# A change to a kernel

A Trainium2 kernel in Tile. Each change is traced through the code before it is run; then its result is given, and at the end why.

## The inputs

From the reference program:

~~~python
D_MODEL = 1024
BATCH = 1
SEQ = 512
DEPTH = 1
DEC_BATCH = 8
DEC_SEQ = 1
PAST_LEN = 2048
PAGE_SIZE = 128
SSM_WIDTH = D_MODEL
SSM_GROUP = 16
SSM_GROUPS = SSM_WIDTH // SSM_GROUP
SSM_STATE = 64
SSM_CHUNK = 128
DT_MIN = 0.001
DT_MAX = 0.1
HEAD_DIM = 64
HEADS_PER_GROUP = 4
DIL_WINDOWS = (128, 512, 2048)
DIL_RATES = (1, 4, 16)
N_DIL_GROUPS = 3
ATTN_HEADS = N_DIL_GROUPS * HEADS_PER_GROUP
ATTN_WIDTH = ATTN_HEADS * HEAD_DIM
SLOT_WIDTH = HEADS_PER_GROUP * HEAD_DIM
Q_BLOCK = 128
ALIBI_MAX_EXP = 8.0
D_FF = 2816
RMS_EPS = 1e-6
IN_WIDTH = SSM_WIDTH + 3 * ATTN_WIDTH + 2 * D_MODEL
kernel_name = "hybrid_s5_dilated_attn_macaron_step"
F32 = jnp.float32
~~~

The reference program's inputs, by name, type and shape:

~~~text
x_prompt: float32 [1, 512, 1024]
x_sample: float32 [8, 1, 1024]
state_ssm_re: float32 [1, 8, 64, 64]
state_ssm_im: float32 [1, 8, 64, 64]
cache_kv_w128: float32 [1, 8, 128, 2, 4, 64]
cache_kv_w512: float32 [1, 8, 512, 2, 4, 64]
cache_kv_w2048: float32 [1, 8, 2048, 2, 4, 64]
ffn1_norm: float32 [1, 1024]
ffn1_w_gate: float32 [1, 1024, 2816]
ffn1_w_up: float32 [1, 1024, 2816]
ffn1_w_down: float32 [1, 2816, 1024]
mix_norm: float32 [1, 1024]
w_in: float32 [1, 1024, 5376]
ssm_lambda_re: float32 [1, 64, 64]
ssm_lambda_im: float32 [1, 64, 64]
ssm_b_re: float32 [1, 64, 64, 16]
ssm_b_im: float32 [1, 64, 64, 16]
ssm_c_re: float32 [1, 64, 16, 64]
ssm_c_im: float32 [1, 64, 16, 64]
ssm_d: float32 [1, 1024]
ssm_log_dt: float32 [1, 64]
w_glu: float32 [1, 1024, 1024]
q_gain: float32 [1, 64]
k_gain: float32 [1, 64]
w_proj_a: float32 [1, 1024, 1024]
w_proj_b: float32 [1, 256, 1024]
w_out: float32 [1, 1024, 1024]
ffn2_norm: float32 [1, 1024]
ffn2_w_gate: float32 [1, 1024, 2816]
ffn2_w_up: float32 [1, 1024, 2816]
ffn2_w_down: float32 [1, 2816, 1024]
~~~

## The kernel

This version passes the check below. Parts that the changes do not touch are left out, as marked.

~~~python
import math
from contextlib import ExitStack
import numpy as np
import concourse.bass as bass
import concourse.tile as tile
from concourse import mybir
from concourse.masks import make_identity
F32 = mybir.dt.float32
F32R = mybir.dt.float32r
I32 = mybir.dt.int32
AF = mybir.ActivationFunctionType
ALU = mybir.AluOpType
AX = mybir.AxisListType
PSUM = bass.MemoryType.PSUM
DRAM = bass.MemoryType.DRAM
D = 1024
DFF = 2816
NT = 520
H = 260
QW = 130
KB = 8
FB = 22
PARTS = ((0, 8), (8, 15), (15, 22))
NP = 32
CW = 144
NC = 136
LENS = (128, 512, 2048)
DILS = (1, 4, 16)
EPS = 1e-6
TCARGS = {"schedule_with_timeline_sim": True}
MAGIC = 12582912.0
K1 = 5
EARLY = 2
SC1, SC2 = 2, 3
NG1, NV = 9, 6
WIN_ORDER = (8, 9, *range(8), *range(10, 20), *range(26, 26 + NG1), *range(20, 26), *range(26 + NG1, 42))
WR, WS, AHEAD = 2, 6, 3
def build(tc, A):
    nc = tc.nc
    V, S, G, T = nc.vector, nc.scalar, nc.gpsimd, nc.tensor
    dma = nc.sync.dma_start
    put = nc.scalar.dma_start
    later = nc.gpsimd.dma_start
    ctx = ExitStack()
    def pool(stack, name, bufs=1, space=None):
        kw = {} if space is None else {"space": space}
        return stack.enter_context(tc.tile_pool(name=name, bufs=bufs, **kw))
    cp = pool(ctx, "cp")
    wp = pool(ctx, "wp")
    xp = pool(ctx, "xp")
    tp = pool(ctx, "tp")
    dp = pool(ctx, "dp", space=DRAM)
    s1p = pool(ctx, "s1p", bufs=2, space=PSUM)
    uD = dp.tile([KB, 128, 4, CW], F32, name="uD")
    xD = dp.tile([KB, 128, NT], F32, name="xD")
    gD = dp.tile([16, 128, NT], F32, name="gD")
    pD = dp.tile([128, NP, 2, 64], F32, name="pD")
    qD = dp.tile([128, NP, 3, 64], F32, name="qD")
    kD = dp.tile([16, 64, 112], F32, name="kD")
    yD = dp.tile([NP, 2, 16, 4, NC], F32, name="yD")
    tokD = dp.tile([3, 8, 768], F32, name="tokD")
    snD = dp.tile([8, 12], F32, name="snD")
    pnD = dp.tile([32, 3], F32, name="pnD")
    state = {"big": None, "copy": None}
    def col(name, shape, ap):
        t = cp.tile(shape, F32, name=name)
        dma(t, ap)
        return t
    def cache_moves():
        for g in (2, 1, 0):
            n = (LENS[g] - 1) * 512
            for b in range(8):
                src = A[f"kv{g}"][b].rearrange("w f -> (w f)")[512:]
                dst = A[f"okv{g}"][b].rearrange("w f -> (w f)")[0:n]
                rows = 512 if g == 2 else 128
                w = n // rows
                src = src.rearrange("(a w) -> a w", w=w)
                dst = dst.rearrange("(a w) -> a w", w=w)
                for a in range(0, rows, 128):
                    yield dst[a:a + 128], src[a:a + 128]
    copies = cache_moves()
    def move_rows(t):
        mv = next(copies, None)
        if mv is not None:
            pace = tp.tile([1, 2], F32, name="pace", tag="pace", bufs=2)
            ins = G.tensor_copy(pace[0:1, 0:1], t[0:1, 0:1])
            with tc.issue_after(ins.ins):
                G.dma_start(mv[0], mv[1])
# ... lines 89 to 106 left out
    class Ring:
        def __init__(self, tiles):
            self.tiles, self.i = tiles, 0
        def next(self):
            t = self.tiles[self.i % len(self.tiles)]
            self.i += 1
            return t
    stream, ahead = units(), []
    raws = Ring([wp.tile([128, 1024], F32, name=f"wr{i}") for i in range(WR)])
    whs = Ring([wp.tile([128, 512], F32R, name=f"wh{i}") for i in range(WS)])
    wls = Ring([wp.tile([128, 512], F32R, name=f"wl{i}") for i in range(WS)])
    def wfetch():
        ap = next(stream, None)
        if ap is None:
            return
        n = ap.shape[1]
        raw = raws.next()
        dma(raw[:, 0:n], ap)
        out = []
        for c in range(0, n, 512):
            w = min(512, n - c)
            h = whs.next()
            l = wls.next()
            S.activation(h[:, 0:w], raw[:, c:c + w], AF.Copy)
            V.tensor_tensor(l[:, 0:w], raw[:, c:c + w], h[:, 0:w], ALU.subtract)
            out.append((h, l))
        ahead.append(out)
    def wnext():
        while len(ahead) < AHEAD:
            n = len(ahead)
            wfetch()
            if len(ahead) == n:
                break
        return ahead.pop(0)
    def bigs(stack, name, n):
        p = pool(stack, name, space=PSUM)
        return Ring([p.tile([128, 2, 512], F32, name=f"{name}{i}") for i in range(n)])
    def big():
        return state["big"].next()
    def mark(i):
        tc.stamp_issue_order_token(i.ins, "products")
    def mm(ps, w, xs, k0=0, k1=None):
        n = len(xs)
        for k in range(k0, n if k1 is None else k1):
            xh, xl = xs[k]
            wh, wl = w[k // 4]
            c = slice(k % 4 * 128, (k % 4 + 1) * 128)
            for j, (a, b) in enumerate(((wh, xh), (wh, xl), (wl, xh))):
                for hf in range(2):
                    i = T.matmul(ps[:, hf, 0:H], lhsT=a[:, c], rhs=b[:, hf * H:(hf + 1) * H],
                                 start=k == 0 and j == 0, stop=k == n - 1 and j == 2)
                    mark(i)
    def two(t):
        return t.rearrange("p (a b) -> p a b", a=2)
    def pv(ps):
        return ps[:, :, 0:H]
    def tmp(tag, bufs=2):
        return tp.tile([128, NT], F32, name="t_" + tag, tag=tag, bufs=bufs)
    def rsqrt(y, v, t, q):
        V.tensor_scalar(t.bitcast(I32), v.bitcast(I32), 1, None, op0=ALU.logical_shift_right)
        V.tensor_scalar(y.bitcast(I32), t.bitcast(I32), -1.0, float(0x5F3759DF), op0=ALU.mult, op1=ALU.add)
        V.tensor_scalar(v, v, -0.5, None, op0=ALU.mult)
        for _ in range(3):
            V.tensor_tensor(q, y, y, ALU.mult)
            V.tensor_tensor(q, q, v, ALU.mult)
            V.scalar_tensor_tensor(y, q, 1.5, y, op0=ALU.add, op1=ALU.mult)
    class Norm:
        def __init__(self, wi):
            self.wi = wi
            self.xs = []
            self.sq = []
        def add(self, x, squares=True):
            m = len(self.xs)
            w = wn[:, self.wi * KB + m:self.wi * KB + m + 1]
            xh = xp.tile([128, NT], F32R, name="xh", tag="xh", bufs=KB)
            xl = xp.tile([128, NT], F32R, name="xl", tag="xl", bufs=KB)
            S.activation(xh, x, AF.Copy, scale=w)
            V.scalar_tensor_tensor(xl, x, w, xh, op0=ALU.mult, op1=ALU.subtract)
            self.xs.append((xh, xl))
            if squares:
                self.add_square(x)
        def add_square(self, x):
            if not self.sq:
                self.acc = tp.tile([128, NT], F32, name="acc", tag="acc", bufs=1)
                S.activation(self.acc, x, AF.Square)
            else:
                sq = tmp("sq")
                S.activation(sq, x, AF.Square)
                V.tensor_tensor(self.acc, self.acc, sq, ALU.add)
            self.sq.append(x)
        def finish(self, mark=lambda i: None):
            self.Q = tp.tile([128, QW], F32, name="Rq", tag="Rq", bufs=1)
            ps = s1p.tile([128, 512], F32, name="s1")
            for q in range(4):
                mark(T.matmul(ps[q * 32:q * 32 + 32, 0:QW], lhsT=ones[:, 0:32], rhs=self.acc[:, q * QW:(q + 1) * QW], start=True, stop=True))
            v, t, x = (tmp(n)[:, 0:QW] for n in "GST")
            V.tensor_scalar(v, ps[:, 0:QW], 1.0 / D, EPS, op0=ALU.mult, op1=ALU.add)
            rsqrt(self.Q, v, t, x)
            R = tp.tile([128, NT], F32, name="R", tag="R", bufs=1)
            for hf in range(2):
                ps = s1p.tile([128, 512], F32, name="s1")
                for q in range(2):
                    r = hf * 64 + q * 32
                    T.matmul(ps[:, q * QW:(q + 1) * QW], lhsT=ident[:, r:r + 1].broadcast_to([128, 128]), rhs=self.Q, start=True, stop=True)
                S.activation(R[:, hf * H:(hf + 1) * H], ps[:, 0:H], AF.Copy)
            return R
    def split(pool_, th, tl, src, bufs, scale=None):
        h = pool_.tile([128, NT], F32R, name=th, tag=th, bufs=bufs)
        l = pool_.tile([128, NT], F32R, name=tl, tag=tl, bufs=bufs)
        if scale is None:
            S.activation(h, src, AF.Copy)
            V.tensor_tensor(l, src, h, ALU.subtract)
        else:
            S.activation(h, src, AF.Copy, scale=scale)
            V.scalar_tensor_tensor(l, src, scale, h, op0=ALU.mult, op1=ALU.subtract)
        return h, l
    def ffn(pf, xs, R, X, last_x, filler, first=()):
        first = list(first)
        def product(tag, early):
            if first:
                ps = first.pop(0)
            else:
                ps = big()
                mm(ps, wnext(), xs)
            t = tmp(tag)
            if early:
                S.activation(two(t), pv(ps), AF.Copy)
                V.tensor_tensor(t, t, R, ALU.mult)
            else:
                V.tensor_tensor(two(t), pv(ps), two(R), ALU.mult)
            return t
        for pi, (m0, m1) in enumerate(PARTS):
            a = []
            for m in range(m0, m1):
# ... lines 241 to 245 left out
                a.append(split(pf, "ah", "al", u, 8))
                for _ in range(2 if m == m0 else 1):
                    move_rows(a[-1][0].bitcast(F32))
                if pi or m:
                    filler()
            for m in range(KB):
                pd = big()
                mm(pd, wnext(), a)
                V.scalar_tensor_tensor(two(X[m]), pv(pd), 0.5, two(X[m]), op0=ALU.mult, op1=ALU.add)
# ... lines 255 to 258 left out
    ffn1 = ExitStack()
    state["big"] = bigs(ffn1, "bigA", 3)
    pf = pool(ffn1, "pf")
    sb = pool(ffn1, "sb")
    wn = col("wn", [128, 3 * KB], A["norms"])
    X = [pf.tile([128, NT], F32, name="x", tag="x", bufs=KB) for m in range(KB)]
    wfetch()
    for m in range(KB):
        dma(X[m], A["xT"][m])
        if m in (1, 3):
            wfetch()
    ones = cp.tile([128, 128], F32, name="ones")
    V.memset(ones, 1.0)
    ident = cp.tile([128, 128], F32, name="ident")
# ... lines 273 to 279 left out
        for ps, w in zip(first, w2):
# ... lines 281 to 287 left out
    def ssm_build():
        t32 = lambda name: sb.tile([128, NP], F32, name=name)
# ... lines 290 to 292 left out
        for g2 in range(2):
            src = A["log_dt"]
            dma(ldt[g2 * 64:(g2 + 1) * 64], bass.AP(tensor=src.tensor, offset=src.offset + g2 * NP, ap=[[0, 64], [1, NP]]))
        bre, bim, cre, cim = (sb.tile([128, NP, 16], F32, name=n) for n in ("bre", "bim", "cre", "cim"))
        for t, n in ((bre, "b_re"), (bim, "b_im"), (cre, "c_re"), (cim, "c_im")):
            dma(t, A[n].rearrange("p (a b) -> p a b", b=16))
        zer = sb.tile([16, 48], F32, name="zer")
        G.memset(zer, 0.0)
        later(kD[:, :, 0:48], zer.unsqueeze(1).broadcast_to([16, 64, 48]))
        dg = sb.tile([16, 64, 16], F32, name="dg")
        dsk = sb.tile([16, 64], F32, name="dsk")
# ... lines 304 to 307 left out
        def exp(out, x):
            V.tensor_scalar(a, x, -87.0, 88.0, op0=ALU.max, op1=ALU.min)
            V.tensor_scalar(b, a, 1.4426950408889634, MAGIC, op0=ALU.mult, op1=ALU.add)
            V.tensor_scalar(b, b, -MAGIC, None, op0=ALU.add)
            V.scalar_tensor_tensor(a, b, -0.693359375, a, op0=ALU.mult, op1=ALU.add)
            V.scalar_tensor_tensor(a, b, 2.12194440054690583e-4, a, op0=ALU.mult, op1=ALU.add)
            V.tensor_scalar(c, a, 1.0 / 5040, None, op0=ALU.mult)
            for n in (720, 120, 24, 6, 2, 1):
                V.scalar_tensor_tensor(c, c, 1.0 / n, a, op0=ALU.add, op1=ALU.mult)
            V.tensor_scalar(e.bitcast(I32), b, 8388608.0, 127 * 8388608.0, op0=ALU.mult, op1=ALU.add)
            V.scalar_tensor_tensor(out, c, 1.0, e, op0=ALU.add, op1=ALU.mult)
# ... lines 319 to 339 left out
        for n in (11, 9, 7, 5, 3):
            s = -1.0 if (n // 2) % 2 else 1.0
            V.scalar_tensor_tensor(c, c, s / fac(n), a, op0=ALU.add, op1=ALU.mult)
        V.scalar_tensor_tensor(c, c, 1.0, th, op0=ALU.add, op1=ALU.mult)
        yield
        V.tensor_scalar(e, a, -1.0 / fac(14), None, op0=ALU.mult)
        for n in (12, 10, 8, 6, 4, 2):
            s = -1.0 if (n // 2) % 2 else 1.0
            V.scalar_tensor_tensor(e, e, s / fac(n), a, op0=ALU.add, op1=ALU.mult)
        wq = [sb.tile([128, NP, 5], F32, name=n) for n in ("wqr", "wqi")]
# ... lines 350 to 370 left out
        def cmul(orr, oi, ar, ai, br, bi, t1, t2):
            V.tensor_tensor(t1, ar, br, ALU.mult)
            V.tensor_tensor(t2, ai, bi, ALU.mult)
            V.tensor_tensor(orr, t1, t2, ALU.subtract)
            V.tensor_tensor(t1, ar, bi, ALU.mult)
            V.tensor_tensor(t2, ai, br, ALU.mult)
            V.tensor_tensor(oi, t1, t2, ALU.add)
# ... lines 378 to 381 left out
        for W in (W4, W32):
# ... lines 383 to 385 left out
            V.tensor_copy(W[1][:, 1], xi)
            if W is W4:
                for sq in (t32("w8r"), t32("w8i")), (t32("w16r"), t32("w16i")), (t32("w32r"), t32("w32i")):
                    cmul(*sq, xr, xi, xr, xi, a, b)
# ... lines 390 to 393 left out
        brr, bri = (sb.tile([128, NP, 16], F32, name=n) for n in ("brr", "bri"))
        t1 = sb.tile([128, 640], F32, name="st1")
        t2 = sb.tile([128, 640], F32, name="st2")
        v3 = lambda t: t[:, 0:512].rearrange("p (a b) -> p a b", b=16)
        bc = lambda t: t.unsqueeze(2).broadcast_to([128, NP, 16])
        cmul(brr, bri, bc(fr), bc(fi), bre, bim, v3(t1), v3(t2))
        yield
        pb = [sb.tile([128, 8, 2, 4, 16], F32, name=n) for n in ("pbr", "pbi")]
        qb = [sb.tile([128, 8, 2, 5, 16], F32, name=n) for n in ("qbr", "qbi")]
        for t in pb + qb:
            G.memset(t, 0.0)
        for qt in range(4):
# ... lines 406 to 408 left out
            def wrev(t):
                w = t[:, pr, 0:4]
                r = bass.AP(tensor=w.tensor, offset=w.offset + 3, ap=[list(w.ap[0]), list(w.ap[1]), [-1, 4], [0, 16]])
                return r
            bb = lambda t: t[:, pr].unsqueeze(2).broadcast_to([128, 8, 4, 16])
            for o, (x0, x1), op in ((pb[0], (brr, bri), ALU.subtract), (pb[1], (bri, brr), ALU.add)):
                V.tensor_tensor(t1v, wrev(wq[0]), bb(x0), ALU.mult)
                V.tensor_tensor(t2v, wrev(wq[1]), bb(x1), ALU.mult)
                for g2 in range(2):
                    r = slice(g2 * 64, g2 * 64 + 64)
                    V.tensor_tensor(o[r, :, g2], t1v[r], t2v[r], op)
                yield
            for ri in range(2):
                for hf in range(2):
                    ps = s1p.tile([128, 512], F32, name="s1")
# ... lines 424 to 426 left out
                    st = sb.tile([128, 512], F32, name="pst", bufs=2)
                    S.activation(st, ps, AF.Copy)
                    for g2 in range(2):
                        r = slice(g2 * 64, g2 * 64 + 64)
                        put(pD[r, qt * 8 + hf * 4:qt * 8 + hf * 4 + 4, ri], st[r].rearrange("p (a b) -> p a b", b=128)[:, :, r])
                yield
# ... lines 433 to 436 left out
            for o, (x0, x1), op in ((qb[0], (cre, cim), ALU.subtract), (qb[1], (cim, cre), ALU.add)):
                V.tensor_tensor(t1v, wb(wq[0]), cb(x0), ALU.mult)
                V.tensor_tensor(t2v, wb(wq[1]), cb(x1), ALU.mult)
                if op == ALU.add:
                    V.tensor_scalar(t1[:, 0:640], t1[:, 0:640], -1.0, None, op0=ALU.mult)
                    op = ALU.subtract
                for g2 in range(2):
                    r = slice(g2 * 64, g2 * 64 + 64)
                    V.tensor_tensor(o[r, :, g2], t1v[r], t2v[r], op)
                yield
            for ri in range(2):
                for g2 in range(2):
                    r = slice(g2 * 64, g2 * 64 + 64)
                    dma(qD[r, pr, ri], qb[ri][r, :, g2].rearrange("p a s c -> p a (s c)")[:, :, 16:80])
            for u in range(2):
                ps = s1p.tile([128, 512], F32, name="s1")
# ... lines 453 to 457 left out
                ks = sb.tile([16, 512], F32, name="ks", bufs=2)
                S.activation(ks, ps[0:16], AF.Copy)
                g0 = (qt * 8 + u * 4) * 2
                k0 = ks.rearrange("p (a b) -> p a b", b=64)[:, :, 0:16]
                V.tensor_tensor(k0, k0, dg[:, g0:g0 + 8], ALU.add)
                dma(kD[:, g0:g0 + 8, 48:112], ks.rearrange("p (a b) -> p a b", b=64))
            yield
        kv_ = kD.rearrange("c (a h) f -> c a h f", h=2)
        for g2 in range(2):
            for s in range(4):
                r0 = g2 * 64 + s * 16
                later(qD[r0:r0 + 16, :, 2], kv_[:, :, g2, (3 - s) * 16:(3 - s) * 16 + 64])
        yield
    W4, W32 = ([cp.tile([128, 2, NP], F32, name=f"{n}{i}") for i in range(2)] for n in ("W4", "W32"))
    A1 = cp.tile([128, 2, NP], F32, name="A1")
    building = ssm_build()
    def fill1():
        next(building, None)
    hold = {}
    def last1(m, x):
        if m == 0:
            hold["n"] = Norm(1)
        dma(xD[m], x)
        hold["n"].add(x)
    ffn(pf, n1.xs, R1, X, last1, fill1, first)
    for _ in building:
        pass
    ffn1.close()
    mid = ExitStack()
    bigB = ExitStack()
    state["big"] = bigs(bigB, "bigB", 2)
    sp = pool(bigB, "sp", bufs=1, space=PSUM)
    qkp = pool(mid, "qkp")
# ... lines 491 to 493 left out
    sel = atp.tile([128, 46], F32, name="sel")
    dma(sel, A["sel"])
    ss = sp.tile([128, 2, 512], F32, name="S2", tag="S2")
    qk = []
    def qk_block(b):
        ps = big()
        mm(ps, wnext(), n2.xs)
        t = qkp.tile([128, NT], F32, name="qk", tag="qk", bufs=12)
        S.activation(two(t), pv(ps), AF.Copy)
        qk.append(t)
        sq = tmp("sq")
        S.activation(sq, t, AF.Square)
        for q in range(4):
            T.matmul(ss[q * 32:q * 32 + 24, 0, 0:QW], lhsT=sel[:, 22 - 2 * b:46 - 2 * b], rhs=sq[:, q * QW:(q + 1) * QW],
                     start=b == 0, stop=b == 11)
    qk_block(0)
    qk_block(1)
    ssm = ExitStack()
    smp = pool(ssm, "smp")
    XS = smp.tile([128, 2, NP, 145], F32, name="XS")
    for ri, n in enumerate(("x0_re", "x0_im")):
        dma(XS[:, ri, :, 0:8], A[n].rearrange("p (a b) -> p a b", b=8))
    V.memset(XS[:, :, :, 8:9], 0.0)
    def uload(u):
        t = smp.tile([128, 4, CW], F32, name="ut", tag="ut", bufs=2)
        later(t, uD[u])
        return t
    mts = Ring([smp.tile([128, 12, 128], F32, name=f"mt{i}") for i in range(3)])
    for t in mts.tiles:
        G.memset(t[0:64, :, 64:128], 0.0)
        G.memset(t[64:128, :, 0:64], 0.0)
    def mload(ap, u, q):
        n = ap.shape[2]
        t = mts.next()
        for g2 in range(2):
            r = slice(g2 * 64, g2 * 64 + 64)
            q(t[r, 0:4 * n, r], ap[r, u * 4:u * 4 + 4].rearrange("p a n c -> p (a n) c"))
        return t
    def bank():
        return s1p.tile([128, 512], F32, name="s1")[:, 0:3 * NC].rearrange("p (a b) -> p a b", b=NC)
    def entry():
        for u in range(NP // 4):
            ut, mp = uload(u), mload(pD, u, dma)
            for a in range(4):
                if a % 2 == 0:
                    ps = big()
                for ri in range(2):
                    mark(T.matmul(ps[:, ri, a % 2 * NC:(a % 2 + 1) * NC], lhsT=mp[:, a * 2 + ri], rhs=ut[:, a, 8:CW], start=True, stop=True))
                if a % 2 == 1:
                    p = u * 4 + a - 1
                    src = ps[:, :, 0:2 * NC].rearrange("p r (a b) -> p r a b", b=NC)
                    S.activation(XS[:, 0, p:p + 2, 9:145], src[:, 0], AF.Copy)
                    V.tensor_copy(XS[:, 1, p:p + 2, 9:145], src[:, 1])
            yield
    entering = entry()
    us = Ring([atp.tile([128, 768], F32, name="us", tag="p", bufs=2)[:, 0:4 * CW].rearrange("p (s t) -> p s t", t=CW) for _ in range(2)])
    for t in us.tiles:
        G.memset(t, 0.0)
    for m in range(KB):
        ps = big()
        mm(ps, wnext(), n2.xs)
        u = us.next()
        for hf, c0, c1 in ((0, 0, 256), (0, 256, 260), (1, 260, 384), (1, 384, 512)):
            o = u[:, c0 // 128:(c1 + 127) // 128, 8 + c0 % 128:8 + (c1 - 1) % 128 + 1]
            src = ps[:, hf, c0 - hf * H:c1 - hf * H]
            r = R2[:, c0:c1]
            if c1 - c0 > 128:
                src, r = (x.rearrange("p (a b) -> p a b", b=128) for x in (src, r))
            else:
                o = o[:, 0]
            V.tensor_tensor(o, src, r, ALU.mult)
        for o in (u[:, 0, 0:8], u[:, 3, NC:CW]):
            V.tensor_tensor(o, ps[:, 1, 512 - H:520 - H], R2[:, 512:520], ALU.mult)
        for s in range(4):
            o = uD[m]
            dma(bass.AP(tensor=o.tensor, offset=o.offset + s * 16 * 4 * CW, ap=[[64 * 4 * CW, 2], [CW, 64], [1, CW]]), u[:, s])
        if m > 1:
            next(entering)
    def scan(p0):
        np_ = NP // 2
        pr = slice(p0, p0 + np_)
        sums = smp.tile([128, 2, np_, 16], F32, name="sums", tag="sums", bufs=1)
        def swap(x):
            return bass.AP(tensor=x.tensor, offset=x.offset + x.ap[1][0],
                           ap=[list(x.ap[0]), [-x.ap[1][0], 2]] + [list(d) for d in x.ap[2:]])
        def advance(out, W, x, add):
            n = 1 if len(x.shape) == 3 else x.shape[3]
            t1, t2 = (tmp(t)[:, 0:2 * np_ * n] for t in "ST")
            w = [c[:, :, pr] for c in W]
            if n == 1:
                t1, t2 = (t.rearrange("p (r a) -> p r a", r=2) for t in (t1, t2))
            else:
                w = [c.unsqueeze(3).broadcast_to([128, 2, np_, n]) for c in w]
                t1, t2 = (t.rearrange("p (r a b) -> p r a b", r=2, b=n) for t in (t1, t2))
            V.tensor_tensor(t1, w[0], x, ALU.mult)
            V.tensor_tensor(t2, w[1], swap(x), ALU.mult)
            V.tensor_tensor(t1, t1, t2, ALU.add)
            V.tensor_tensor(out, add, t1, ALU.add)
        def at(j):
            return XS[:, :, pr, 8 + j:8 + j + 121:8]
        for j in range(1, 8):
            advance(sums, W4, sums if j > 1 else at(1), at(1 + j))
            yield
        for b in range(16):
            advance(XS[:, :, pr, 16 + 8 * b], W32, XS[:, :, pr, 8 + 8 * b], sums[:, :, :, b])
            if b % 4 == 3:
                yield
        for j in range(7):
            advance(at(j + 1), W4, at(j), at(j + 1))
            yield
        x0 = [XS[:, ri, pr, 0:8] for ri in range(2)]
        xn = [XS[:, ri, pr, 137:145] for ri in range(2)]
        t = tmp("S")[:, 0:8 * np_].rearrange("p (a b) -> p a b", b=8)
        ab = lambda ri: A1[:, ri, pr].unsqueeze(2).broadcast_to([128, np_, 8])
        for o, a, b, op in ((0, 0, 0, ALU.add), (0, 1, 1, ALU.subtract), (1, 0, 1, ALU.add), (1, 1, 0, ALU.add)):
            V.tensor_tensor(t, ab(a), x0[b], ALU.mult)
            V.tensor_tensor(xn[o], xn[o], t, op)
        for ri in range(2):
            later(A["ostate"][ri][:, pr], XS[:, ri, pr, 136:145])
        yield
    def scans():
        yield from scan(0)
        yield from scan(NP // 2)
    scanning = scans()
    def fill2(n=1):
        for _ in range(n):
            next(scanning, None)
    for b in range(2, 12):
        qk_block(b)
        if b < 4:
            next(entering, None)
        fill2(SC1 if b > 2 else 0)
    rh = tp.tile([128, NT], F32R, name="rh", tag="acc", bufs=1)[0:24]
    rl = atp.tile([128, NT], F32R, name="rl", tag="d0", bufs=1)[0:24]
    nq = [atp.tile([128, 768], F32, name="nq", tag="p", bufs=2) for _ in range(2)]
    rv, rt, rq, rs = (nq[0][:, i * QW:(i + 1) * QW] for i in range(4))
    V.memset(rv, 1.0)
    for q in range(4):
        r = slice(q * 32, q * 32 + 24)
        V.scalar_tensor_tensor(rv[r], ss[r, 0, 0:QW], 1.0 / 64, n2.Q[r], op0=ALU.mult, op1=ALU.mult)
    V.tensor_tensor(rv, rv, n2.Q, ALU.mult)
    V.tensor_scalar(rv, rv, EPS, None, op0=ALU.add)
    rsqrt(rs, rv, rt, rq)
    V.tensor_tensor(rs, rs, n2.Q, ALU.mult)
    qh, ql = (nq[1][:, i * QW:(i + 1) * QW].bitcast(F32R) for i in range(2))
    S.activation(qh, rs, AF.Copy)
    V.tensor_tensor(ql, rs, qh, ALU.subtract)
    for q in range(4):
        c, r = slice(q * QW, (q + 1) * QW), slice(q * 32, q * 32 + 24)
        S.activation(rh[:, c], qh[r], AF.Copy)
        S.activation(rl[:, c], ql[r], AF.Copy)
    def normalise(b):
        e = atp.tile([24, 128], F32R, name="bco", tag="bco", bufs=2)
        S.activation(e.rearrange("p (a b) -> p a b", b=64), ident[0:24, 2 * b:2 * b + 2].unsqueeze(2).broadcast_to([24, 2, 64]), AF.Copy)
        for hf in range(2):
            c = slice(hf * H, (hf + 1) * H)
            ps = s1p.tile([128, 512], F32, name="s1")
            T.matmul(ps[:, 0:H], lhsT=e, rhs=rh[:, c], start=True, stop=False)
            T.matmul(ps[:, 0:H], lhsT=e, rhs=rl[:, c], start=False, stop=True)
            V.scalar_tensor_tensor(qk[b][:, c], ps[:, 0:H], gains[:, b // 6:b // 6 + 1], qk[b][:, c], op0=ALU.mult, op1=ALU.mult)
        if b >= 6:
            later(A["okT"][b - 6], qk[b][:, 0:512])
    def gate(i):
        ps = big()
        mm(ps, wnext(), n2.xs)
        t = tmp("sq")
        S.activation(two(t), pv(ps), AF.Copy)
        put(gD[i], t)
    def leave():
        for u in range(NP // 4):
            mt, ut, ps = mload(qD, u, later), uload(u), big()
            for a in range(4):
                p = u * 4 + a
                out = ps[:, a // 2, a % 2 * NC:(a % 2 + 1) * NC]
                mark(T.matmul(out, lhsT=mt[:, a * 3], rhs=XS[:, 0, p, 0:NC], start=True, stop=False))
                mark(T.matmul(out, lhsT=mt[:, a * 3 + 1], rhs=XS[:, 1, p, 0:NC], start=False, stop=False))
                mark(T.matmul(out, lhsT=mt[:, a * 3 + 2], rhs=ut[:, a, 0:NC], start=False, stop=True))
            S.activation(XS[:, 0, u * 4:u * 4 + 4, 0:NC].rearrange("p (x a) b -> p x a b", x=2),
                         ps[:, :, 0:2 * NC].rearrange("p x (a b) -> p x a b", b=NC), AF.Copy)
            if u % 2 == 1:
                p = u * 4 - 4
                for g2 in range(2):
                    for t in range(4):
                        r0 = g2 * 64 + t * 16
                        dma(yD[p:p + 8, g2, :, t].rearrange("a k j -> k a j"), XS[r0:r0 + 16, 0, p:p + 8, 0:NC])
            yield
    Rt = atp.tile([128, 5], F32, name="Rt")
    pt = s1p.tile([128, 512], F32, name="s1")
    for r in range(5):
        n = min(128, NT - r * 128)
        T.matmul(pt[0:n, r:r + 1], lhsT=R2[:, r * 128:r * 128 + n], rhs=ident[:, 0:1], start=True, stop=True)
    S.activation(Rt[:, 0:4], pt[:, 0:4], AF.Copy)
    S.activation(Rt[0:8, 4:5], pt[0:8, 4:5], AF.Copy)
    leaving = leave()
    for i in range(NG1):
        gate(i)
        fill2(SC2)
        if i > 4:
            next(leaving, None)
    for _ in scanning:
        pass
    vt = atp.tile([128, 4, 768], F32, name="vt")
    vtok = atp.tile([128, 768], F32, name="vtok", tag="p", bufs=2)[0:8]
    for b in range(6):
        ps = big()
        mm(ps, wnext(), n2.xs)
        v = tmp("sq")
        S.activation(two(v), pv(ps), AF.Copy)
        pt = s1p.tile([128, 512], F32, name="s1")
        for r in range(4):
            T.transpose(pt[:, r * 128:(r + 1) * 128], v[:, r * 128:(r + 1) * 128], ident)
        for r in range(4):
            S.activation(vt[:, r, b * 128:(b + 1) * 128], pt[:, r * 128:(r + 1) * 128], AF.Copy, scale=Rt[:, r:r + 1])
        pt = s1p.tile([128, 512], F32, name="s1")
        T.transpose(pt[0:8, 0:128], v[:, 512:520], ident)
        S.activation(vtok[:, b * 128:(b + 1) * 128], pt[0:8, 0:128], AF.Copy, scale=Rt[0:8, 4:5])
        normalise(2 * b)
        normalise(2 * b + 1)
        if b > 1:
            next(leaving, None)
    later(A["ovt"].rearrange("r p f -> p r f"), vt)
    def new_rows(kv, t):
        for g in range(3):
            later(A[f"okv{g}"][:, LENS[g] - 1, kv * 256:(kv + 1) * 256], t[:, g * 256:(g + 1) * 256])
    new_rows(1, vtok)
    later(tokD[2], vtok)
    for base in (0, 6):
        o = atp.tile([128, 768], F32, name="tok", tag="p", bufs=2)[0:8]
        for hf in range(2):
            pt = s1p.tile([128, 512], F32, name="s1")
            for b in range(3):
                T.transpose(pt[0:8, b * 128:(b + 1) * 128], qk[base + hf * 3 + b][:, 512:520], ident)
            S.activation(o[:, hf * 384:(hf + 1) * 384], pt[0:8, 0:384], AF.Copy)
        later(tokD[base // 6], o)
        if base:
            new_rows(0, o)
    ob = [atp.tile([128, NT], F32, name="ob", tag="ob", bufs=2) for _ in range(2)]
    d1 = atp.tile([128, 256], F32, name="d1")
    dma(d1, A["dist1"])
    def attention(r):
        d0 = atp.tile([128, 512], F32, name="d0", tag="d0", bufs=1)
        dma(d0, A["dist0"][r])
        qc = slice(r * 128, (r + 1) * 128)
        for hp in range(2):
            po = s1p.tile([128, 512], F32, name="s1")
            for h2 in range(2):
# ... lines 740 to 742 left out
                ps = sp.tile([128, 2, 512], F32, name="S2", tag="S2")
                for g in range(3):
                    q, k = qk[g * 2 + hp], qk[6 + g * 2 + hp]
                    kc = slice(0, 512) if g == 0 else qc
                    o = ps[:, 0] if g == 0 else ps[:, 1, (g - 1) * 128:g * 128]
                    T.matmul(o, lhsT=q[pr, qc], rhs=k[pr, kc], start=True, stop=True)
                p = atp.tile([128, 768], F32, name="p", tag="p", bufs=2)
                V.scalar_tensor_tensor(p[:, 0:512], d0, slope, ps[:, 0], op0=ALU.mult, op1=ALU.add)
                V.scalar_tensor_tensor(p[:, 512:768], d1, slope, ps[:, 1, 0:256], op0=ALU.mult, op1=ALU.add)
                st = atp.tile([128, 4], F32, name="st", tag="st", bufs=3)
                V.tensor_reduce(st[:, 0:1], p, AX.X, ALU.max, negate=True)
                S.activation(p, p, AF.Exp, bias=st[:, 0:1], accum_out=st[:, 1:2])
                V.reciprocal(st[:, 2:3], st[:, 1:2])
                S.activation(p, p, AF.Copy, scale=st[:, 2:3])
                pT = atp.tile([128, 6, 128], F32, name="pT", tag="pT", bufs=2)
                for x in range(2):
                    pt = s1p.tile([128, 512], F32, name="s1")
                    for j in range(3):
                        T.transpose(pt[:, j * 128:(j + 1) * 128], p[:, (x * 3 + j) * 128:(x * 3 + j + 1) * 128], ident)
                    S.activation(pT[:, x * 3:x * 3 + 3], pt[:, 0:384].rearrange("p (a b) -> p a b", b=128), AF.Copy)
                for j in range(6):
                    g = max(0, j - 3)
                    rk = j if j < 4 else r
                    T.matmul(po[pr, 0:128], lhsT=vt[:, rk, g * 256 + h * 64:g * 256 + h * 64 + 64], rhs=pT[:, j],
                             start=j == 0, stop=j == 5)
                yield
            S.activation(ob[hp][:, qc], po[:, 0:128], AF.Copy)
    def all_attention():
        for r in range(4):
            yield from attention(r)
    attending = all_attention()
    ys = []
    def y_block(m):
        y = tmp("G")
        src = yD[m * 4:m * 4 + 4].rearrange("a g k t j -> (a g k) t j")
        later(y[:, 0:512].rearrange("p (t j) -> p t j", t=4), src[:, :, 8:NC])
        later(y[:, 512:520], src[:, 0, 0:8])
        q = tmp("T")
        S.activation(q, y, AF.Square)
        V.tensor_scalar(q, q, 0.044715, 1.0, op0=ALU.mult, op1=ALU.add)
        V.tensor_tensor(q, q, y, ALU.mult)
        S.activation(q, q, AF.Tanh, scale=math.sqrt(2.0 / math.pi))
        V.scalar_tensor_tensor(y, q, 1.0, y, op0=ALU.add, op1=ALU.mult)
        ys.append(split(yp, "yh", "yl", y, KB, scale=0.5))
    for i in range(NG1, NG1 + 2):
        gate(i)
        next(attending)
        next(leaving, None)
        next(attending)
    for _ in leaving:
        pass
    ssm.close()
    late = ExitStack()
    yp = pool(late, "yp")
    saps = ExitStack()
    sap = pool(saps, "sap")
    sc = sap.tile([128, 3, 8, 4], F32, name="sc")
    pk = sap.tile([128, 3, 32], F32, name="pk")
    oh = sap.tile([128, 8, 8], F32, name="oh")
    dma(oh, A["oneh"].rearrange("p (a b) -> p a b", b=8))
    sbias = sap.tile([32, 384], F32, name="sbias")
    dma(sbias, A["sbias"])
    def cached(b, kv):
        t = sap.tile([128, 3, 4, 64], F32, name="kvt", tag="kvt", bufs=2)
        for g in range(3):
            src = A[f"kv{g}"][b]
            n = LENS[g] // DILS[g]
            src = src.rearrange("(n d) f -> n d f", d=DILS[g])[:, 0, kv * 256:(kv + 1) * 256]
            dma(t[:, g], src.rearrange("n (h d) -> n h d", d=64))
        return t
    def samples():
        for b in range(8):
            kt = cached(b, 0)
            qb = sap.tile([128, 3, 4, 64], F32, name="qb", tag="qb", bufs=2)
            row = tokD[0, b]
            dma(qb, bass.AP(tensor=row.tensor, offset=row.offset, ap=[[0, 128], [256, 3], [64, 4], [1, 64]]))
            V.tensor_tensor(qb, qb, kt, ALU.mult)
            V.tensor_reduce(sc[:, :, b, :], qb, AX.X, ALU.add)
            yield
        s8 = sap.tile([8, 12], F32, name="s8")
        q8, k8 = (sap.tile([128, 768], F32, name="tok8", tag="qb", bufs=2)[0:8] for _ in range(2))
        later(q8, tokD[0])
        later(k8, tokD[1])
        V.tensor_tensor(q8, q8, k8, ALU.mult)
        V.tensor_reduce(s8, q8.rearrange("p (a b) -> p a b", b=64), AX.X, ALU.add)
        later(snD, s8)
        L = sap.tile([32, 388], F32, name="L")
        st = sap.tile([32, 4], F32, name="sst")
        for b in range(8):
            later(L[b * 4:b * 4 + 4, 384:387], snD[b].rearrange("(g h) -> h g", h=4))
        pt = s1p.tile([128, 512], F32, name="s1")
        for g in range(3):
            T.transpose(pt[0:32, g * 128:(g + 1) * 128], sc[:, g].rearrange("p a b -> p (a b)"), ident)
        V.tensor_tensor(L[:, 0:384], pt[0:32, 0:384], sbias, ALU.add)
        V.tensor_reduce(st[:, 0:1], L[:, 0:387], AX.X, ALU.max, negate=True)
        S.activation(L[:, 0:387], L[:, 0:387], AF.Exp, bias=st[:, 0:1], accum_out=st[:, 1:2])
        V.reciprocal(st[:, 2:3], st[:, 1:2])
        V.tensor_scalar(L[:, 0:387], L[:, 0:387], st[:, 2:3], None, op0=ALU.mult)
        later(pnD, L[:, 384:387])
        pt = s1p.tile([128, 512], F32, name="s1")
        for g in range(3):
            T.transpose(pt[:, g * 32:(g + 1) * 32], L[:, g * 128:(g + 1) * 128], ident[0:32, 0:32])
        V.tensor_copy(pk, pt[:, 0:96].rearrange("p (a b) -> p a b", b=32))
        pn = sap.tile([8, 12], F32, name="pn")
        later(pn, pnD.rearrange("(b h) g -> b (h g)", h=4))
        yield
        v8 = sap.tile([128, 768], F32, name="tok8", tag="qb", bufs=2)[0:8]
        later(v8, tokD[2])
        o8 = sap.tile([8, 256], F32, name="o8")
        for g in range(3):
# ... lines 853 to 857 left out
        for b in range(8):
# ... lines 859 to 862 left out
            s = sap.tile([128, 256], F32, name="pv8", tag="pv8", bufs=2)
            V.tensor_tensor(s, vf[:, 0], vf[:, 1], ALU.add)
            V.tensor_tensor(s, s, vf[:, 2], ALU.add)
            ps = s1p.tile([128, 512], F32, name="s1")
            T.matmul(ps[0:8, 0:256], lhsT=oh[:, b], rhs=s, start=True, stop=True)
            V.tensor_tensor(o8, o8, ps[0:8, 0:256], ALU.add)
            yield
        pt = s1p.tile([128, 512], F32, name="s1")
# ... lines 871 to 876 left out
    for i in range(NG1 + 2, 16):
        gate(i)
        next(attending)
        if len(ys) < KB:
            y_block(len(ys))
        next(attending)
        if len(ys) < KB:
            y_block(len(ys))
        next(sampling, None)
    for _ in attending:
        pass
    ya = []
    for m in range(KB):
        ps = big()
        mm(ps, wnext(), ys)
        s = tmp("S")
# ... lines 893 to 896 left out
        ya.append(split(xp, "xh", "xl", t, KB))
        next(sampling, None)
        next(sampling, None)
    for _ in sampling:
        pass
    saps.close()
    obp = pool(late, "obp")
    obs = [split(obp, "oh_", "ol_", ob[hp], 2) for hp in range(2)]
    mg = []
    for m in range(KB):
        pb = big()
        mm(pb, wnext(), obs)
        pa = big()
        mm(pa, wnext(), ya)
        ga, gb = tmp("G"), tmp("S")
        dma(ga, gD[m])
        dma(gb, gD[8 + m])
        V.tensor_tensor(ga, ga, R2, ALU.mult)
        V.tensor_tensor(gb, gb, R2, ALU.mult)
# ... lines 916 to 924 left out
    for m in range(KB):
        ps = big()
        mm(ps, wnext(), mg)
        x = tmp("T")
        dma(x, xD[m])
        V.tensor_tensor(two(x), pv(ps), two(x), ALU.add)
        dma(xD[m], x)
        n3.add(x)
    late.close()
    mid.close()
    bigB.close()
    state["big"] = bigs(fin, "bigC", 3)
    pf = pool(fin, "pf2")
    X = []
    for m in range(KB):
        x = pf.tile([128, NT], F32, name="x", tag="x", bufs=KB)
        dma(x, xD[m])
        X.append(x)
    R3 = n3.finish()
    def last2(m, x):
        dma(A["oyT"][m], x)
    ffn(pf, n3.xs, R3, X, last2, lambda: None)
    assert next(copies, None) is None
    fin.close()
    ctx.close()
def token_order():
    c = np.arange(512)
    return 4 * (c % 128) + c // 128
def u_order():
    return np.arange(D).reshape(KB, 4, 2, 16).transpose(0, 2, 3, 1).reshape(D)
def consts():
    t = token_order()
    big = np.float32(1e32)
    q = t.reshape(4, 128)
    dist0 = q[:, :, None] - t[None, None, :]
    d0 = np.where((dist0 >= 0) & (dist0 <= 128), dist0.astype(np.float32), big).astype(np.float32)
    w = q[0]
    dd = (w[:, None] - w[None, :]).astype(np.float64)
# ... lines 963 to 980 left out
def wlay(w):
    k, m = w.shape
    return np.ascontiguousarray(w.reshape(k // 128, 128, m // 128, 128).transpose(2, 1, 0, 3)).reshape(m // 128, 128, k)
def prep(inp):
    f = {k: np.asarray(v) for k, v in inp.items()}
    c = np.ascontiguousarray
    x = np.concatenate([f["x_prompt"][0][token_order()], f["x_sample"][:, 0]], 0)
    pp = lambda a: c(a.reshape((NP, 2) + a.shape[1:]))
    a = {
        "xT": c(x.T).reshape(KB, 128, NT),
        "norms": c(np.concatenate([f[n][0].reshape(KB, 128).T for n in ("ffn1_norm", "mix_norm", "ffn2_norm")], 1)),
        "gains": c(np.stack([np.concatenate([f[n][0]] * 2) for n in ("q_gain", "k_gain")], 1)),
        "dskip": c(f["ssm_d"][0].reshape(64, 16).T),
        "log_dt": c(f["ssm_log_dt"][0].reshape(NP, 2).T),
        "wg1": wlay(f["ffn1_w_gate"][0]), "wu1": wlay(f["ffn1_w_up"][0]), "wd1": wlay(f["ffn1_w_down"][0]),
        "wg2": wlay(f["ffn2_w_gate"][0]), "wu2": wlay(f["ffn2_w_up"][0]), "wd2": wlay(f["ffn2_w_down"][0]),
# ... lines 997 to 999 left out
    for n in ("re", "im"):
        a["lam_" + n] = c(pp(f["ssm_lambda_" + n][0]).transpose(1, 2, 0)).reshape(128, NP)
        a["b_" + n] = c(pp(f["ssm_b_" + n][0]).transpose(1, 2, 0, 3)).reshape(128, NP * 16)
        a["c_" + n] = c(pp(f["ssm_c_" + n][0]).transpose(1, 3, 0, 2)).reshape(128, NP * 16)
        s = f["state_ssm_" + n][0].reshape(8, NP, 2, 64)
        a["x0_" + n] = c(s.transpose(2, 3, 1, 0)).reshape(128, NP * 8)
    for g, w in enumerate(LENS):
        a[f"kv{g}"] = c(f[f"cache_kv_w{w}"][0].reshape(8, w, 512))
    a.update(consts())
    return a
OUTS = {
    "oyT": (KB, 128, NT), "ostate": (2, 128, NP, 9), "okT": (6, 128, 512), "ovt": (4, 128, 768),
    "okv0": (8, 128, 512), "okv1": (8, 512, 512), "okv2": (8, 2048, 512),
}
def post(r):
# ... lines 1015 to 1018 left out
    ys = c(y[512:])[:, None]
    st = r["ostate"].reshape(2, 2, 64, NP, 9)
    pst = [c(st[i, :, :, :, 0].transpose(2, 0, 1)).reshape(1, 1, 64, 64) for i in range(2)]
    sst = [c(st[i, :, :, :, 1:].transpose(3, 2, 0, 1)).reshape(1, 8, 64, 64) for i in range(2)]
# ... lines 1023 to 1028 left out
def kernel(**inputs):
    import concourse.bacc as bacc
    from concourse.bass_utils import run_bass_kernel_spmd
    arrays = prep(inputs)
    nc = bacc.Bacc("TRN2", target_bir_lowering=False, num_devices=1)
    aps = {n: nc.dram_tensor("in_" + n, a.shape, mybir.dt.from_np(a.dtype), kind="ExternalInput").ap() for n, a in arrays.items()}
    for n, s in OUTS.items():
        aps[n] = nc.dram_tensor("out_" + n, s, F32, kind="ExternalOutput").ap()
    with tile.TileContext(nc, schedule_with_timeline_sim=True) as tc:
        build(tc, aps)
    r = run_bass_kernel_spmd(nc, [{"in_" + n: a for n, a in arrays.items()}], core_ids=[0])
    return post({n: r.results[0]["out_" + n] for n in OUTS})
~~~

## The check

Each version is built for the chip and then run in the instruction-level simulator with its race detector on. The run must end, and the outputs must be finite and agree with the reference within bounds. A version can fail by a data race, a semaphore race, a deadlock, NaN or inf, wrong values, a read of memory that it has not written, or a refusal by the build. The simulator fills memory that was never written with NaN and refuses most reads of bytes that still belong to an earlier tile. Tile gives a tile its slot at its first write; tiles of one tag take their slots in the order in which the code first writes them, while other ready work may be reordered; a deadlock over slots is found when the kernel is built. The race detector takes semaphore waits and drains, with what follows from them, as order. Queue order serves between TensorE's matmuls and transposes, except in the row-tile case below; on another engine it does not order a compute instruction's write after an earlier compute instruction's read, whatever the distance. It also counts as data races, when nothing orders them, two engines on one PSUM bank and 32-partition quadrant, reads included; two matmuls from different row tiles of one tiling mode into one bank and quadrant; and two Pool instructions in which different Q7 cores both read or both write the same 16 partitions, the cores being counted from each operand's start partition. A wait on an engine's compute instruction covers its earlier compute instructions. Most reads of SBUF or PSUM bytes last written under another tensor's name are refused, padding included.

## Change 1, to the kernel above

~~~diff
--- before.py
+++ after.py
@@ -31,7 +31,8 @@
 MAGIC = 12582912.0
 K1 = 5
 EARLY = 2
-SC1, SC2 = 2, 3
+SC = 1.6
+LV = (18, 19, 20, 21, 24, 25, 26, 27)
 NG1, NV = 9, 6
 WIN_ORDER = (8, 9, *range(8), *range(10, 20), *range(26, 26 + NG1), *range(20, 26), *range(26 + NG1, 42))
 WR, WS, AHEAD = 2, 6, 3
@@ -572,7 +573,7 @@
     def scan(p0):
         np_ = NP // 2
         pr = slice(p0, p0 + np_)
-        sums = smp.tile([128, 2, np_, 16], F32, name="sums", tag="sums", bufs=1)
+        sums = smp.tile([128, 2, np_, 16], F32, name="sums", tag="sums", bufs=2)
         def swap(x):
             return bass.AP(tensor=x.tensor, offset=x.offset + x.ap[1][0],
                            ap=[list(x.ap[0]), [-x.ap[1][0], 2]] + [list(d) for d in x.ap[2:]])
@@ -596,7 +597,7 @@
             yield
         for b in range(16):
             advance(XS[:, :, pr, 16 + 8 * b], W32, XS[:, :, pr, 8 + 8 * b], sums[:, :, :, b])
-            if b % 4 == 3:
+            if b % 2:
                 yield
         for j in range(7):
             advance(at(j + 1), W4, at(j), at(j + 1))
@@ -612,17 +613,46 @@
             later(A["ostate"][ri][:, pr], XS[:, ri, pr, 136:145])
         yield
     def scans():
-        yield from scan(0)
-        yield from scan(NP // 2)
+        lo, hi = scan(0), scan(NP // 2)
+        for order in ((lo,) * 7, (lo, hi) * 8, (lo, hi) * 7 + (hi,), (lo,), (hi,) * 8):
+            for x in order:
+                next(x, None)
+                yield
     scanning = scans()
-    def fill2(n=1):
-        for _ in range(n):
+    paced = {"n": 0, "s": 0, "l": 0}
+    def pace(n=1):
+        paced["n"] += n
+        while paced["s"] < paced["n"] * SC:
             next(scanning, None)
+            paced["s"] += 1
+        while paced["l"] < 8 and LV[paced["l"]] <= paced["n"]:
+            next(leaving)
+            paced["l"] += 1
+    def leave():
+        for u in range(NP // 4):
+            mt, ut, ps = mload(qD, u, later), uload(u), big()
+            for a in range(4):
+                p = u * 4 + a
+                out = ps[:, a // 2, a % 2 * NC:(a % 2 + 1) * NC]
+                mark(T.matmul(out, lhsT=mt[:, a * 3], rhs=XS[:, 0, p, 0:NC], start=True, stop=False))
+                mark(T.matmul(out, lhsT=mt[:, a * 3 + 1], rhs=XS[:, 1, p, 0:NC], start=False, stop=False))
+                mark(T.matmul(out, lhsT=mt[:, a * 3 + 2], rhs=ut[:, a, 0:NC], start=False, stop=True))
+            S.activation(XS[:, 0, u * 4:u * 4 + 4, 0:NC].rearrange("p (x a) b -> p x a b", x=2),
+                         ps[:, :, 0:2 * NC].rearrange("p x (a b) -> p x a b", b=NC), AF.Copy)
+            if u % 2 == 1:
+                p = u * 4 - 4
+                for g2 in range(2):
+                    for t in range(4):
+                        r0 = g2 * 64 + t * 16
+                        dma(yD[p:p + 8, g2, :, t].rearrange("a k j -> k a j"), XS[r0:r0 + 16, 0, p:p + 8, 0:NC])
+            yield
+    leaving = leave()
+    pace(2)
     for b in range(2, 12):
         qk_block(b)
         if b < 4:
             next(entering, None)
-        fill2(SC1 if b > 2 else 0)
+        pace()
     rh = tp.tile([128, NT], F32R, name="rh", tag="acc", bufs=1)[0:24]
     rl = atp.tile([128, NT], F32R, name="rl", tag="d0", bufs=1)[0:24]
     nq = [atp.tile([128, 768], F32, name="nq", tag="p", bufs=2) for _ in range(2)]
@@ -659,24 +689,6 @@
         t = tmp("sq")
         S.activation(two(t), pv(ps), AF.Copy)
         put(gD[i], t)
-    def leave():
-        for u in range(NP // 4):
-            mt, ut, ps = mload(qD, u, later), uload(u), big()
-            for a in range(4):
-                p = u * 4 + a
-                out = ps[:, a // 2, a % 2 * NC:(a % 2 + 1) * NC]
-                mark(T.matmul(out, lhsT=mt[:, a * 3], rhs=XS[:, 0, p, 0:NC], start=True, stop=False))
-                mark(T.matmul(out, lhsT=mt[:, a * 3 + 1], rhs=XS[:, 1, p, 0:NC], start=False, stop=False))
-                mark(T.matmul(out, lhsT=mt[:, a * 3 + 2], rhs=ut[:, a, 0:NC], start=False, stop=True))
-            S.activation(XS[:, 0, u * 4:u * 4 + 4, 0:NC].rearrange("p (x a) b -> p x a b", x=2),
-                         ps[:, :, 0:2 * NC].rearrange("p x (a b) -> p x a b", b=NC), AF.Copy)
-            if u % 2 == 1:
-                p = u * 4 - 4
-                for g2 in range(2):
-                    for t in range(4):
-                        r0 = g2 * 64 + t * 16
-                        dma(yD[p:p + 8, g2, :, t].rearrange("a k j -> k a j"), XS[r0:r0 + 16, 0, p:p + 8, 0:NC])
-            yield
     Rt = atp.tile([128, 5], F32, name="Rt")
     pt = s1p.tile([128, 512], F32, name="s1")
     for r in range(5):
@@ -684,14 +696,9 @@
         T.matmul(pt[0:n, r:r + 1], lhsT=R2[:, r * 128:r * 128 + n], rhs=ident[:, 0:1], start=True, stop=True)
     S.activation(Rt[:, 0:4], pt[:, 0:4], AF.Copy)
     S.activation(Rt[0:8, 4:5], pt[0:8, 4:5], AF.Copy)
-    leaving = leave()
     for i in range(NG1):
         gate(i)
-        fill2(SC2)
-        if i > 4:
-            next(leaving, None)
-    for _ in scanning:
-        pass
+        pace()
     vt = atp.tile([128, 4, 768], F32, name="vt")
     vtok = atp.tile([128, 768], F32, name="vtok", tag="p", bufs=2)[0:8]
     for b in range(6):
@@ -709,8 +716,7 @@
         S.activation(vtok[:, b * 128:(b + 1) * 128], pt[0:8, 0:128], AF.Copy, scale=Rt[0:8, 4:5])
         normalise(2 * b)
         normalise(2 * b + 1)
-        if b > 1:
-            next(leaving, None)
+        pace()
     later(A["ovt"].rearrange("r p f -> p r f"), vt)
     def new_rows(kv, t):
         for g in range(3):
~~~

### Trace

1. Hunks in order.
 - Constants: `SC1, SC2` become `SC = 1.6` and an eight-entry `LV`.
 - `sums` in pool `smp` goes from `bufs=1` to `bufs=2`.
 - The chain over `b` yields on odd `b` instead of every fourth.
 - `scans` interleaves `lo` and `hi`. `fill2` becomes `pace`, and `leave` moves up, touching `qD`, `uD`, `XS`, `yD` and the `bigB` banks.
 - `pace(2)` comes before the qk loop, and `pace()` follows each qk block.
 - The old `leave` body goes, along with the later `leaving = leave()`.
 - The gate loop calls `pace()`. The drain `for _ in scanning: pass` is removed.
 - The v loop calls `pace()` in place of `next(leaving, None)`.

2. Names. `pace` reads `leaving` only when called, and `leaving = leave()` precedes `pace(2)`. The tile named `pace` in `move_rows` is local to that function. `leave` uses `mload`, `uload` and `big`, all defined earlier. `next(leaving)` has no default, but `leave` yields for u = 0..7 and `LV` has eight entries, so no StopIteration can occur.

3. Space. `sums` is 2·16·16·4 = 2048 bytes per partition, so growth is 2048. The visible sum in bytes:
 - `cp`: wn 96, ones 512, ident 512, W4 and W32 1024, A1 256, gains about 32, together 2432.
 - `wp`: 2·4096 + 12·2048 = 32768.
 - `xp`: 16·2080 = 33280.
 - `tp`: 8·2080 + 2080 + 544 + 2080 + 64 = 21408.
 - `qkp`: 24960.
 - `atp`: 192 + 6144 + 2080 + 1024 + 32 + 12288 + 4160 + 1024 + 96 + 6144 = 33184.
 - `smp`: 37120 + 4608 + 18432 + 4096 = 64256.
 
 The total is 212288. The Trainium skill's SBUF page gives about 208 KiB usable on trn2, about 212,800. That leaves about 500 bytes, less whatever lines left out hold. It fits on what is printed, with little to spare.

4. Does the second slot of `sums` matter? `lo` first writes its tile at scan step 1 and `hi` at its own first step, which is step 9, while `lo` still needs its tile for the `b` chain. With two slots both live together. Each generator asks once, so no third request waits. No slot cycle arises here.

5. Yields per scan. The j loop 1..7 gives 7, the `b` loop with odd `b` gives 8, the j loop 0..6 gives 7, and the tail gives 1, making 23. In `scans`, `lo` is called 7 + 8 + 7 + 1 = 23 times. `hi` is called 8 + 8 + 8 = 24 times, the last exhausted. The whole order has 7 + 16 + 15 + 1 + 8 = 47 outer steps. If all were taken, both scans would be complete.

6. Are 47 steps taken? `while paced["s"] < paced["n"] * SC` leaves s at the ceiling of 1.6n.
 - `pace(2)`: n = 2, limit 3.2, s = 4.
 - Ten qk blocks: n = 12, limit 19.2, s = 20.
 - Nine gates: n = 21, limit 33.6, s = 34.
 - Six v blocks: n = 27, limit 43.2, s = 44.
 
 No printed line calls `pace` or advances `scanning` after that, and the draining loop was removed. The later gate loops only call `next(leaving, None)`. Steps 45, 46 and 47 are never emitted.

7. What is lost? Steps 1-7 are `lo`, 8-23 alternate, 24-37 alternate, 38 is `hi`, 39 is `lo`, and 40-47 are `hi`. By step 38 `hi` has had 8 + 7 + 1 = 16 calls, so by step 44 it has had 21. Calls 16 to 22 of `hi` are `advance(at(j + 1), ...)` for j = 0..6, and call 23 is the tail. Call 22 (j = 6) and call 23 are missing. Call 23 holds `later(A["ostate"][ri][:, pr], XS[:, ri, pr, 136:145])` with `pr` = 16..31. That is the only printed write to that half of `ostate`, and `lo` covers only pairs 0..15. Half of the output `ostate` is therefore never written, for both `ri`. `post` reads all of it through `st = r["ostate"].reshape(2, 2, 64, NP, 9)`.

8. Is `leave` after the scan of its pairs? u = 0 comes at n = 18. There s = ceil(28.8) = 29, so `lo` has had 7 + 8 + 3 = 18 calls, meaning the last loop has run j = 0, 1, 2 only. `leave` reads `XS[:, 0, p, 0:NC]` for p = 0..3, where columns of residues 4 to 7 modulo 8 within the prompt range (12, 13 and so on) do not yet hold their prefix. Tile orders accesses as the code writes them, so the matmul really does read the unfinished values. They are finite, because `entry` wrote columns 9..144.

9. The later places of the same kind.
 - u = 3 at n = 21 has s = 34. `lo` has had 7 + 8 + 6 = 21 calls, so j = 6 (call 22, step 36) is still owed.
 - u = 0..3 also overwrite `XS[:, 0, ..., 0:NC]` with outputs, before the `lo` tail at step 39 (n = 25 takes s to 40, n = 24 to 39). That tail multiplies by `x0`, columns 0:8, now the output of `leave`.
 - u = 4 at n = 24: pace runs scans first, s = 39, and `hi` has had 16 calls, only j = 0 done.
 - u = 7 at n = 27 has `hi` at 21 calls.
 
 The y values and the `lo` half of `ostate` are therefore wrong but finite.

10. Is `entry` ahead of the earlier scan? In the projection loop `next(entering)` runs for m = 2..7, giving u = 0..5. b = 2 and b = 3 give u = 6 and 7, pairs 24..31. `pace(2)` runs four `lo` steps on pairs 0..15, written by u = 0..3. `hi` starts at step 9. n = 4 gives limit 6.4, s = 7, and n = 5 gives s = 8, so step 9 comes at n = 6 (qk block b = 5), after b = 3. All `hi` inputs are present, so no unwritten SBUF is read.

11. Deadlock and races. `leave` uses its `mt`, `ut` and `big` tiles in code order and is done with them inside its own step, and `tmp("S")` and `tmp("T")` are consumed within each `advance`. The `mt` ring tiles hold zero off-diagonal blocks from `for t in mts.tiles`, and `mload` writes only the diagonal ones, so the moved block changes nothing. `leave` u = 0 follows `ssm_build`, which filled `qD`. The matmuls name the same banks and starts as before. The new interleave stays on tracked tiles, and an overwritten `XS` is ordered by Tile against its readers. Nothing here stops the run.

12. Weighing. Two faults are certain on every schedule: the scan tail of `hi` is never emitted, leaving half of `ostate` unwritten, and `leave` reads unfinished states. The values from the second are finite, while the first leaves output bytes in the NaN fill of never-written memory. The finiteness test on the outputs should meet that before any comparison with the reference. Should output memory start as zeros instead, the same faults would show as wrong values. The forecast is a failure by NaN in `ostate`.

Verdict before the run: it produces NaN or inf (chance of passing: 3 in 100).

### Result

The version produced NaN or inf.

~~~text
output 0 (1, 512, 1024): relative error 2.123e-02 (under 2e-2 is asked for); farthest at (0, 56, 584): -53.76295852661133 for -11.493965148925781
output 1 (8, 1, 1024): relative error 1.544e-05 (under 2e-2 is asked for); farthest at (1, 0, 923): -151.4339141845703 for -151.45704650878906
output 2 (1, 1, 64, 64): relative error nan (under 2e-2 is asked for); farthest at (0, 0, 32, 0): nan for -0.0182925034314394; 2048 of 4096 elements are not finite
output 3 (1, 1, 64, 64): relative error nan (under 2e-2 is asked for); farthest at (0, 0, 32, 0): nan for -0.013712955638766289; 2048 of 4096 elements are not finite
output 4 (1, 1, 128, 2, 4, 64): relative error 9.822e-07 (under 2e-2 is asked for); farthest at (0, 0, 58, 0, 0, 54): -13.8651704788208 for -13.865097045898438
output 5 (1, 1, 512, 2, 4, 64): relative error 9.834e-07 (under 2e-2 is asked for); farthest at (0, 0, 106, 0, 0, 49): 24.9970760345459 for 24.997148513793945
output 6 (1, 1, 512, 2, 4, 64): relative error 9.892e-07 (under 2e-2 is asked for); farthest at (0, 0, 56, 0, 3, 36): -17.46426010131836 for -17.46432876586914
output 7 (1, 8, 64, 64): relative error nan (under 2e-2 is asked for); farthest at (0, 0, 32, 0): nan for -0.18600988388061523; 16384 of 32768 elements are not finite
output 8 (1, 8, 64, 64): relative error nan (under 2e-2 is asked for); farthest at (0, 0, 32, 0): nan for -0.25709664821624756; 16384 of 32768 elements are not finite
output 9 (1, 8, 128, 2, 4, 64): relative error 7.123e-07 (under 2e-2 is asked for); farthest at (0, 7, 127, 0, 2, 22): 3.9345545768737793 for 3.9344968795776367
output 10 (1, 8, 512, 2, 4, 64): relative error 4.762e-07 (under 2e-2 is asked for); farthest at (0, 7, 511, 0, 1, 6): -34.2425651550293 for -34.24263000488281
output 11 (1, 8, 2048, 2, 4, 64): relative error 2.468e-07 (under 2e-2 is asked for); farthest at (0, 0, 2047, 0, 2, 2): -16.705106735229492 for -16.70515251159668
~~~

## Trying a fix

Steps 6 and 7 found it: outputs 2, 3, 7 and 8 are half nonfinite from index 32, pair 16. Output 0's 2.123e-02 fits steps 8 and 9. The repair must finish `lo` by n = 18 and `hi` by n = 24; the rate `SC` alone does both.

~~~diff
--- before.py
+++ after.py
@@ -32,5 +32,5 @@
 K1 = 5
 EARLY = 2
-SC = 1.6
+SC = 2.2
 LV = (18, 19, 20, 21, 24, 25, 26, 27)
 NG1, NV = 9, 6
~~~

At n = 18 the limit 39.6 gives s = 40, past the `lo` tail at step 39, before u = 0. At n = 21, 46.2 gives s = 47, past the `hi` tail at step 46, before u = 4. The first `hi` step, 9, moves to n = 4, still after the last `next(entering, None)` at b = 3. No tile is added and space is unchanged. The remaining risk is a scheduling effect of earlier scan steps, which seems small. Chance of passing: 93 in 100.

The patched version passed the check.

The pass confirms that `SC = 2.2` cures both faults with `LV` kept; the patched version was not run on a chip. "must finish `lo` by n = 18" holds only while `LV` stays. Later thresholds alone would not do, since at `SC = 1.6` only 44 steps are emitted by n = 27 and the `hi` tail is step 46; together with the drain of `scanning` restored, thresholds after the last scan steps would be another remedy, which was not run. All 47 steps are out at n = 21, so the v blocks carry none. No printed line checks that `scanning` is exhausted; a check belongs before `ssm.close()`, where it would catch a missing tail but not an early `leave`.

## Why change 1 failed

The rule comes from the code: an output range whose only store is never emitted stays unwritten, and Tile orders a read only after the writes emitted before it. Before the change, `fill2` had asked for 36 scan steps before the first `leave`, past the 19 yields of `lo`; its 45 steps in all covered 38 yields, and `for _ in scanning: pass` stood as a guard. A chip would also return unwritten state and wrong y.

The trace in hindsight. The forecast was right. Steps 6 and 7 decided it, and their counts hold. Step 6 is false in one sentence that changes nothing: of the two later gate loops only the first calls `next(leaving, None)`, and both also advance `attending`; neither advances `scanning`.

Step 9 is false in two parts. One is that the `lo` half of `ostate` is wrong as a whole: `leave` overwrites only `XS[:, 0, ..., 0:NC]`, columns 0 to 135, and column 136 was finished by the `b` chain at `lo` call 15. Only columns 137 to 144, the sample states, are spoiled. The other is that the y values are wrong without exception: the sample columns 0 to 7 were still intact when `leave` read them, as output 1 shows, and the prompt columns whose prefix was already finished are right too.

The result settles the doubt of step 12 about fill or zeros in output memory, and the space left open in step 3 by unseen lines: the version built. Output 0 bears out step 8, and the patched version brings it within its bound.

To carry over. When a draining loop over a generator is replaced by a paced budget, multiply the final count by the rate, compare it with the number of yields, and check that each consumer's threshold falls after the last producer step that writes what it reads or reads what it overwrites.
